# A change to a kernel

A Trainium2 kernel in raw Bass. Each change is traced through the code before it is run; then its result is given, and at the end why.

## The inputs

From the reference program:

~~~python
D_MODEL = 1024
BATCH = 1
SEQ = 256
DEPTH = 2
DEC_BATCH = 8
DEC_SEQ = 8
PAST_LEN = 256
PAGE_SIZE = 128
N_META = 16
N_A_LAYERS = DEPTH // 2
N_B_LAYERS = DEPTH - N_A_LAYERS
RWKV_HEAD = 64
RWKV_HEADS = D_MODEL // RWKV_HEAD
DECAY_LORA = 64
AAA_LORA = 64
GATE_LORA = 128
LNX_EPS = 64e-5
DIFF_HEAD = 64
DIFF_HEADS = D_MODEL // (2 * DIFF_HEAD)
QK_WIDTH = 2 * DIFF_HEADS * DIFF_HEAD
V_WIDTH = DIFF_HEADS * 2 * DIFF_HEAD
Q_BLOCK = 128
SUBLN_EPS = 1e-5
N_EXPERTS = 16
N_GROUPS = 4
EXPERTS_PER_GROUP = N_EXPERTS // N_GROUPS
TOPK_GROUPS = 1
TOP_K = 2
D_EXPERT = 512
LN_EPS = 1e-5
DEEPNORM_ALPHA = (2 * DEPTH) ** 0.25
DEEPNORM_BETA = (8 * DEPTH) ** -0.25
kernel_name = 'yoco_rwkv7_diffattn_grouped_moe_step'
~~~

The reference program's inputs, by name, type and shape:

~~~text
x_prompt: float32 [1, 256, 1024]
x_sample: float32 [8, 8, 1024]
cache_k: float32 [20, 128, 16, 64]
cache_v: float32 [20, 128, 8, 128]
page_table: int32 [8, 2]
state_wkv: float32 [8, 1, 16, 64, 64]
state_shift: float32 [8, 1, 1024]
meta_tokens: float32 [16, 1024]
rwkv_mix: float32 [1, 6, 1024]
rwkv_w_rkv: float32 [1, 3, 1024, 1024]
rwkv_decay_w0: float32 [1, 1024]
rwkv_decay_w1: float32 [1, 1024, 64]
rwkv_decay_w2: float32 [1, 64, 1024]
rwkv_a_w0: float32 [1, 1024]
rwkv_a_w1: float32 [1, 1024, 64]
rwkv_a_w2: float32 [1, 64, 1024]
rwkv_g_w1: float32 [1, 1024, 128]
rwkv_g_w2: float32 [1, 128, 1024]
rwkv_kk_ka: float32 [1, 2, 1024]
rwkv_r_k: float32 [1, 16, 64]
rwkv_lnx: float32 [1, 2, 1024]
rwkv_w_out: float32 [1, 1024, 1024]
w_kv_shared: float32 [1024, 2048]
diff_w_q: float32 [1, 1024, 1024]
diff_lambda: float32 [1, 4, 64]
diff_subln: float32 [1, 128]
diff_w_out: float32 [1, 1024, 1024]
router_w: float32 [1024, 16]
router_b: float32 [16]
moe_w_gate: float32 [2, 16, 1024, 512]
moe_w_up: float32 [2, 16, 1024, 512]
moe_w_down: float32 [2, 16, 512, 1024]
post_ln: float32 [2, 2, 2, 1024]
~~~

## The kernel

This version passes the check below. Parts that the changes do not touch are left out, as marked.

~~~python
from contextlib import ExitStack
import math
import numpy as np
import concourse.bass as bass
from concourse import mybir
ALU = mybir.AluOpType
ACT = mybir.ActivationFunctionType
AX = mybir.AxisListType.X
F32 = mybir.dt.float32
I32 = mybir.dt.int32
U32 = mybir.dt.uint32
FR = mybir.dt.float32r
P = 128
D = 1024
NC = D // P
# ... lines 16 to 19 left out
T = TP + TS
H, N = 16, 64
C = 64
NFULL = TP // C
ORDER = [(TP, TS)] + [(C * i, min(C, TP - C * i)) for i in range(NFULL + 1)]
NCH = len(ORDER)
LEVELS = [3] + [max(w - 1, 1).bit_length() for _, w in ORDER[1:]]
# ... lines 27 to 41 left out
LI = 0.8 - 0.6 * math.exp(-0.3)
# ... lines 43 to 47 left out
ARENA = 53168
SLOT, NSLOT = 4096, 6
# ... lines 50 to 61 stand in the diff
    "sub_act": (("sl_sq", 8), ("sl_s", 1)),
}
# ... lines 64 to 71 left out
def after(stage, n):
    return n + (SHARED[stage][1] if stage in SHARED else 0)
# ... lines 74 to 112 left out
    at, out = {}, []
    n = 0
    for k, v in parts.items():
        at[k] = (n, v.shape[1])
# ... lines 117 to 119 left out
def build(nc, I, O, const, at):
    ctx = ExitStack()
    with ctx:
        sems = {}
        def S(name):
            name = SHARED.get(name, (name, 0))[0]
            if name not in sems:
                sems[name] = ctx.enter_context(nc.semaphore(name))
            return sems[name]
        A = ctx.enter_context(nc.sbuf_tensor("arena", [P, ARENA], F32))
        ps = ctx.enter_context(nc.psum_tensor("ps", [P, 8, 512], F32))
# ... lines 131 to 134 left out
        def cut(n, where=None):
            if where is not None:
                return A[:, where:where + n]
            v = A[:, top[0]:top[0] + n]
            top[0] += n
            assert top[0] <= ARENA, top
            return v
        cut(NSLOT * SLOT)
        def slot_no(n):
            for first in (L_MOE0, L_MOE1):
# ... lines 145 to 151 stand in the diff
        def w_in(n):
            return slot(n).rearrange("p (k n) -> p k n", k=NC)
        def w_down(n):
            return slot(n).rearrange("p (k n) -> p k n", k=NF)
        def landed(n, half=0):
            loads = [m for m in range(n + 1) if slot_no(m) == slot_no(n)]
            if half:
                loads = [m for m in loads if L_MOE0 <= m < L_KV or m >= L_MOE1]
            return 16 * len(loads)
# ... lines 161 to 174 left out
        ident, ones, bones = cst("ident"), cst("ones"), cst("bones")
        eps_ln, eps_lnx = common[:, at["eps"][0]:at["eps"][0] + 1], common[:, at["eps"][0] + 1:at["eps"][0] + 2]
        mixv = [par[:, 8 * i:8 * i + 8] for i in range(6)]
        dw0, aw0, kk0, ka, rkv_, lnx0, lnx1 = [par[:, 48 + 8 * i:56 + 8 * i] for i in range(7)]
# ... lines 179 to 183 left out
        base = top[0]
        seventh = base + 7 * NC * T
        rT, kT_, vT_, sgT, T1, T2, T3 = [chan(cut(NC * T)) for _ in range(7)]
        lora0 = top[0]
# ... lines 188 to 191 left out
        gw2 = cut(1024)
        hg = cut(T)
# ... lines 194 to 208 left out
        KK, BB, VV = vT_, T1, T2
# ... lines 210 to 212 left out
        RAV = [cut(NC * 192, o).rearrange("p (c n) -> p c n", c=NC) for o in (2 * SLOT + 2560, 0, 1536)]
        SAV = [cut(1024, o).rearrange("p (h n) -> p h n", h=H) for o in (3 * SLOT, 3072)]
        BKt = [cut(1024, o).rearrange("p (c n) -> p c n", c=NC) for o in (3 * SLOT + 1024, 5 * SLOT + 2048)]
        GH = [cut(2048, o).rearrange("p (h n) -> p h n", h=H) for o in (3 * SLOT + 2048, SLOT + 1440)]
        DEC = [cut(8, SLOT + 3488 + 8 * i) for i in range(3)]
        DECS = cut(64, SLOT + 3512).rearrange("p (c b) -> p c b", c=NC)
        ST = cut(512, 5 * SLOT + 3072).rearrange("p (c n) -> p c n", c=NC)
        STS = cut(4096, 4 * SLOT).rearrange("p (c b n) -> p c b n", c=NC, b=SB)
        NAT = [cut(1024, 3 * SLOT + 1024 * i) for i in range(4)]
# ... lines 222 to 228 stand in the diff
                for t in range(3)] for i, part in enumerate(("hi", "lo"))]
        SQ = A[:, base + NC * T + 5 * D:base + NC * T + 6 * D]
# ... lines 231 to 289 left out
        rows_at, norm_at = base + 5 * NC * T + 2 * D, base + 5 * NC * T + 2 * D + 1280
# ... lines 291 to 305 left out
        st4 = [cut(8) for _ in range(2)]
# ... lines 307 to 315 stand in the diff
                    for i, part in enumerate(("hi", "lo"))]
        lora_at = base + 7 * NC * T
# ... lines 318 to 324 left out
        rx_lo_ = [split_at(f"rx_lo{i}", half, base + (4 + i) * NC * T) for i in range(3)]
        def rx_part(i, h, c):
# ... lines 327 to 338 stand in the diff
            return v
# ... lines 340 to 345 left out
        def inverse_at(k, level, hf):
            return sum(2 * n for n in LEVELS[:k]) + 2 * level + hf + 1
# ... lines 348 to 356 left out
        def overflow(eng, l, who, block, before, after_all, start=None):
# ... lines 358 to 385 left out
        def parts(s):
            if s < len(TURNS) - 1:
# ... lines 388 to 393 stand in the diff
                return
            eng.wait_ge(sem, value)
        @block.sync
        def _(sp):
            prime(sp, "sp")
            def load(n, src):
                sp.dma_start(w_in(n) if src.shape[0] == D else w_down(n),
                             src.rearrange("(k p) n -> p k n", p=P)).then_inc(S(f"w_full{slot_no(n)}"), 16)
            def ld(dst, src, name):
                sp.dma_start(dst, src).then_inc(S(name), 16)
# ... lines 404 to 410 left out
            for i, w in enumerate((1, 0, 2)):
                for j in range(2):
                    if 2 * i + j == 5:
# ... lines 414 to 424 stand in the diff
                    src = (wg, wu, wd)[k][bass.ds(expert, 1)].rearrange("a (p k) n -> p (a k n)", p=P)
                    sp.dma_start(slot(n)[:, half], src[:, half]).then_inc(sem, 16)
                def more_blocks():
                    sp.wait_ge(S("route_ready"), layer + 1)
                    def before():
                        sp.wait_ge(S("down_mm"), 2 * (PAIRS * (layer + 1) - 1))
# ... lines 431 to 437 left out
                def free(i, half):
                    if i == NSLOT:
                        if half == 0:
                            sp.wait_ge(S("tile_mm"), 3 * (layer + 1))
                    elif i > NSLOT:
                        j, k = (i - NSLOT - 1) // 6, (i - NSLOT - 1) % 6 // 2
                        sp.wait_ge(S(("gate_mm", "up_mm", "down_mm")[k]), 2 * (PAIRS * layer + j) + 1 + half)
# ... lines 445 to 450 stand in the diff
                            sp.wait_ge(S("s_av"), UNITS - SB + max((5, 6, 8, 7)[0 if i < 2 else 2:i + 1]))
                        if layer == 1 and i >= 4:
                            sp.wait_ge(S("pw_lo"), 40)
                for j in range(PAIRS):
                    for k in range(3):
                        if j == PAIRS - 1 and k == 1:
                            more_blocks()
                        for e, half in ((0, 0), (1, 0), (0, 1), (1, 1)) if j == 0 or (j, k) == (PAIRS - 1, 2) else ((0, 0), (0, 1), (1, 0), (1, 1)):
                            i = 6 * j + 2 * k + e
                            if j == PAIRS - 1 and k == 2:
                                free(i, 1)
                                cols = slice(512 * half, 512 * half + 512)
# ... lines 463 to 493 left out
        def _(pool):
            def ld(dst, src, name):
                pool.dma_start(dst, src).then_inc(S(name), 16)
# ... lines 497 to 526 left out
            for bp in range(4):
                pool.wait_ge(S("wkvs_ready"), after("wkvs_ready", 2 * (bp + 1)))
                for e in range(2):
                    pool.dma_start(O["new_wkv_sample"][2 * bp + e, 0].rearrange("h i j -> i h j"),
# ... lines 531 to 546 stand in the diff
            def remainder(l):
                pool.wait_ge(S("xtm_hi"), 3 * l + 1)
# ... lines 549 to 554 stand in the diff
            pool.wait_ge(S("ln_x"), 6)
            ld(aconst, cd[:, aconst0:aconst0 + nA], "in_aconst")
# ... lines 557 to 559 left out
            pool.wait_ge(S("proj_mm"), 8)
# ... lines 561 to 581 left out
            pool.wait_ge(S("proj_mm"), 12)
            past(0)
            pool.wait_ge(S("proj_mm"), 16)
            past(1)
            rows_out("k", "ktm_ready", KTM)
# ... lines 587 to 593 stand in the diff
                past(b)
            pool.wait_ge(S("z2_ready"), after("z2_ready", 8))
# ... lines 596 to 610 left out
        def _(pe):
            prime(pe, "pe")
            def mm(out, lhsT, rhs, start=True, stop=True):
                return pe.matmul(out, lhsT, rhs, start=start, stop=stop)
# ... lines 615 to 651 left out
                    m = mm(ps[tiles[c % 4], 5, 0:T], rc("heads")[:, 32 * c:32 * c + 32], KK[:, c, :], c < 4, c >= 4)
# ... lines 653 to 754 left out
            def right_sides(k):
                if k == NCH - 1:
                    pe.wait_ge(S("o_ready"), k - 1)
                else:
                    pe.wait_ge(S("gh_ready"), 4 * (k + 1) + 1)
                if k == 0:
                    pe.wait_ge(S("qs_ready"), after("qs_ready", 2))
                wait(pe, S("st_ready"), k - 1)
                for c in range(NC):
                    for q in QH:
                        if k == 0:
                            m = mm(ps[q, 4, 64 * c:64 * c + 64], QS[q, c, 1, :], ident[q, q])
                        else:
                            m = mm(ps[q, 4, 64 * c:64 * c + 64], RAV[k % 3][q, c, 64:128], ST[q, c, :])
                m.then_inc(S("u_mm"), 1)
# ... lines 770 to 780 left out
            def outcome(k):
                pe.wait_ge(S("sa_ready"), 2 * k + 2)
                if k:
                    for c in range(NC):
                        for q in QH:
                            mm(ps[q, 4, 64 * c:64 * c + 64], ST[q, c, :], RAV[k % 3][q, c, 0:64], c == 0, False)
                for c in range(NC):
# ... lines 788 to 799 stand in the diff
                    pe.wait_ge(S("os_ready"), 1)
                    pe.wait_ge(S("mv_ready"), 2)
# ... lines 802 to 824 left out
            for k in range(NCH):
# ... lines 826 to 828 left out
                for lv in range(1, LEVELS[k]):
# ... lines 830 to 838 left out
                    for hf in range(2):
# ... lines 840 to 846 left out
                        for c in range(4 * hf, 4 * hf + 4):
                            for q in QH:
                                m = mm(ps[q, 2 + hf, 256 + 64 * (c % 4):320 + 64 * (c % 4)], XI[q, c, :], YI[q, c, :])
# ... lines 850 to 893 stand in the diff
                    pe.wait_ge(S("px_hi"), x0 + k + 1)
# ... lines 895 to 900 stand in the diff
                        if k == NC - 1:
# ... lines 902 to 910 stand in the diff
                t0, n = KTILE[t]
# ... lines 912 to 1062 left out
            def experts(l, n0):
# ... lines 1064 to 1113 left out
                for j in range(PAIRS):
                    if j == PAIRS - 1:
# ... lines 1116 to 1121 left out
                            pe.wait_ge(*over("o_y", NOV * (l + 1) - 1, 1))
                            pe.wait_ge(*over("o_add", NOV * (l + 1) - 1, 6))
# ... lines 1124 to 1130 stand in the diff
                for c in range(NC):
                    m = pe.transpose(ps[:, c, t0:t0 + n], YT[0:n, t, P * c:P * c + P], ident[0:n, 0:n])
# ... lines 1133 to 1261 left out
            turn_out(UNITS - 1)
# ... lines 1263 to 1275 stand in the diff
        def _(act):
            prime(act, "act")
            def f(out, in_, func, **k):
                return act.activation(out, in_, func, **k)
            def copy(out, in_):
                return act.copy(out, in_)
            def ld(dst, src, name):
                act.dma_start(dst, src).then_inc(S(name), 16)
            cd = I["const"]
# ... lines 1285 to 1337 left out
            def solved(k):
                for hp in range(2):
                    act.wait_ge(S("sa_mm"), k + 1)
                    copy(SAV[k % 2].rearrange("p (c e) n -> p e c n", e=2)[0:64, hp],
                         ps[0:64, 6 + hp, :].rearrange("p (c n) -> p c n", c=NC)).then_inc(S("sa_ready"), 1)
            def outcome(k):
                t0, w = ORDER[k]
                act.wait_ge(S("o_mm"), k + 1)
                copy(T3[:, :, t0:t0 + w], bank(4).rearrange("p (c t) -> p c t", c=NC)[:, :, 0:w]).then_inc(S("o_ready"), 1)
# ... lines 1347 to 1393 left out
            for n in range(24):
# ... lines 1395 to 1420 left out
                if n >= 21 and n < 23:
# ... lines 1422 to 1436 stand in the diff
                f(SQ[0:n], YT[0:n, t, :], ACT.Square, bias=lsum[1][0:n, t:t + 1], accum_out=lsum[2][0:n, t:t + 1])
# ... lines 1438 to 1440 left out
            def more_block(l, n):
                act.wait_ge(*over("o_gather", n, 1))
                for c in range(NC):
                    m = f(oXg[:, c, :], ps[:, c // 4, P * (c % 4):P * (c % 4) + P], ACT.Identity,
                          scale=turn_gb[l][0][:, c:c + 1], bias=turn_gb[l][1][:, c:c + 1])
# ... lines 1446 to 1455 left out
            def gathered(q, i):
                act.wait_ge(S("xg_mm"), 4 * q + i + 1)
                for c in (2 * i, 2 * i + 1):
                    m = f(Xg[q % 2][:, c, :], ps[:, i % 2, QUAD * (c % 2):QUAD * (c % 2) + QUAD], ACT.Identity,
                          scale=turn_gb[q // 4][0][:, c:c + 1], bias=turn_gb[q // 4][1][:, c:c + 1])
                m.then_inc(S("xga_ready"), 1)
            def pair(l, j):
# ... lines 1463 to 1476 left out
                for hf in range(2):
                    act.wait_ge(S("down_mm"), 2 * g + 2 if j < PAIRS - 1 else 2 * g + 1 + hf)
# ... lines 1479 to 1484 stand in the diff
                t0, n = TOK[t]
                act.wait_ge(S("nt_mm"), 14 * l + 2 * t + 1)
                copy(XNT[:, 0:4, t0:t0 + n], ps[:, 2 * t, 0:4 * n].rearrange("p (c n) -> p c n", c=4)).then_inc(S("nt_a"), 1)
# ... lines 1488 to 1510 left out
            def pw_hi(co):
                n = L_KV + co // 4
                if co % 4 == 0:
                    act.wait_ge(S(f"w_full{slot_no(n)}"), landed(n))
                wait(act, S("proj_mm"), co - 1)
# ... lines 1516 to 1539 stand in the diff
            pw_hi(0)
# ... lines 1541 to 1607 left out
            for i in range(UNITS):
# ... lines 1609 to 1619 left out
                copy(OB[i % 2], bank(6, 256)).then_inc(S("ob_ready"), 1)
            act.wait_ge(S("s_oev"), UNITS)
# ... lines 1622 to 1628 stand in the diff
            wide_hi(1, 1, L_DO, 1)
            for c in range(NC):
                act.wait_ge(S("z2_ready"), after("z2_ready", c + 1))
# ... lines 1632 to 1638 left out
        def _(dve):
            prime(dve, "dve")
            tt, tsc, stt, cp = dve.tensor_tensor, dve.tensor_scalar, dve.scalar_tensor_tensor, dve.tensor_copy
# ... lines 1642 to 1725 left out
            def right_sides(k):
                dve.wait_ge(S("u_mm"), k + 1)
# ... lines 1728 to 1737 stand in the diff
                tt(T3[:, :, TP:T], bank(4).rearrange("p (c t) -> p c t", c=NC), QS[:, :, 0, :], ALU.add).then_inc(S("os_ready"), 1)
            def sample_state(b):
                dve.wait_ge(S("ss_mm"), after("ss_mm", b + 1))
# ... lines 1741 to 1744 left out
            def chunk(k):
# ... lines 1746 to 1760 left out
                for lv in range(1, LEVELS[k]):
                    if k == 1 and lv == 3:
                        sample_outcome()
# ... lines 1764 to 1769 stand in the diff
                        if lv < LEVELS[k] - 1:
                            dve.copy_predicated(XI[:, h4, :], level("low", lv, 4), half(2 + hf, 0))
                        dve.copy_predicated(XU[k % 2][:, h4, :], level("up", lv, 4), half(2 + hf, 256)).then_inc(S("inv_ready"), 1)
# ... lines 1773 to 1779 left out
                    if k + 1 < NCH:
                        if k == 0:
                            for part in ((0,), (1, 2))[lv - 1]:
# ... lines 1783 to 1790 stand in the diff
                if c == 1:
# ... lines 1792 to 1828 left out
            dve.drain().then_inc(S("prep_ready"), 1)
# ... lines 1830 to 1859 stand in the diff
                tt(lo, w_in(L_KV + co // 4)[:, :, P * (co % 4):P * (co % 4) + P], hi.bitcast(F32), ALU.subtract
                   ).then_inc(S("pw_lo"), 1)
            def wide_lo(place, m0, n0, k):
                dve.wait_ge(S("pw_hi"), m0 + k + 1)
                hi, lo = [v[:, :].rearrange("p (s n) -> p s n", s=2) for v in PW[2 * place][k % 2]]
                tt(lo, wide(n0, k), hi.bitcast(F32), ALU.subtract).then_inc(S("pw_lo"), 1)
# ... lines 1866 to 1883 stand in the diff
                tsc(lsum[1][0:n, t:t + 1], lsum[0][0:n, 2 * t:2 * t + 1], lsum[0][0:n, 2 * t + 1:2 * t + 2], -1.0 / D,
# ... lines 1885 to 2170 left out
            for i in range(UNITS):
# ... lines 2172 to 2192 left out
                if 2 <= i + 1 < UNITS:
# ... lines 2194 to 2202 stand in the diff
                    stt(aOT[:, c, :], aOT[:, c, :], subv, bank(6 + c % 2, T), ALU.mult, ALU.mult).then_inc(S("z2_ready"), 1)
# ... lines 2204 to 2226 left out
def kernel(**inputs):
# ... lines 2228 to 2231 left out
    const, at = constants()
    arrays, I, O = {"in_const": const}, {}, {}
    for name in _INS:
        arrays["in_" + name] = _np.ascontiguousarray(inputs[name])
    for key, a in arrays.items():
        I[key[3:]] = nc.dram_tensor(key, a.shape, mybir.dt.from_np(a.dtype), kind="ExternalInput").ap()
    for name, shape in _OUTS:
        O[name] = nc.dram_tensor("out_" + name, shape, F32, kind="ExternalOutput").ap()
# ... lines 2240 to 2242 left out
~~~

## The check

Each version is built for the chip and then run in the instruction-level simulator with its race detector on. The run must end, and the outputs must be finite and agree with the reference within bounds. A version can fail by a data race, a semaphore race, a deadlock, NaN or inf, wrong values, a read of memory that it has not written, or a refusal by the build. The simulator fills memory that was never written with NaN and refuses most reads of bytes that still belong to an earlier tile. The race detector takes semaphore waits and drains, with what follows from them, as order. Queue order serves between TensorE's matmuls and transposes, except in the row-tile case below; on another engine it does not order a compute instruction's write after an earlier compute instruction's read, whatever the distance. It also counts as data races, when nothing orders them, two engines on one PSUM bank and 32-partition quadrant, reads included; two matmuls from different row tiles of one tiling mode into one bank and quadrant; and two Pool instructions in which different Q7 cores both read or both write the same 16 partitions, the cores being counted from each operand's start partition. A wait on an engine's compute instruction covers its earlier compute instructions. Most reads of SBUF or PSUM bytes last written under another tensor's name are refused, padding included.

## Change 1, to the kernel above

~~~diff
--- before.py
+++ after.py
@@ -50,12 +50,14 @@
 L_RKV, L_WO, L_MOE0, L_KV, L_Q, L_DO, L_MOE1 = 0, 6, 8, 56, 60, 62, 64
 CHAINS = {
     "stage_mm": (("xt_mm", 6), ("par_mm", 1), ("lora_mm", 1), ("kks_mm", 1), ("gl_mm", 1), ("kk_mm", 8), ("lz_mm", 16),
-                 ("nat_in_mm", 8), ("qs_mm", 2), ("ss_mm", 8), ("wkvs_mm", 8), ("wkvp_mm", 1), ("gn_mm", 8), ("gn_vm", 1),
-                 ("bn_mm", 8), ("gr_mm", 8), ("g_mm", 8)),
+                 ("nat_in_mm", 8), ("qs_mm", 2), ("ss_mm", 8), ("wkvs_mm", 8), ("g_mm", 2), ("ma_mm", 4), ("bn_mm", 2),
+                 ("va_mm", 1), ("mb_mm", 2), ("bt_mm", 4), ("vb_mm", 1), ("gu_mm", 2), ("gr_mm", 2), ("gv_mm", 2),
+                 ("gx_mm", 10), ("wkvp_mm", 1)),
     "stage_act": (("xt_half", 3), ("lora_ev", 1), ("kks_ev", 1), ("gl_ev", 1), ("lz_ev", 16), ("nat_ev", 8), ("qs_ready", 2),
-                  ("savb_ready", 8), ("wkvs_ready", 8), ("wkvp_ready", 1), ("gn_sq", 8), ("gn_s", 1)),
-    "stage_dve": (("mix_ready", 48), ("kk_scale", 1), ("kk_ready", 8), ("past_ready", 1), ("rkr_ready", 8),
-                  ("gn_c", 8), ("gr_ready", 1), ("bn_ev", 8), ("gr_ev", 8), ("z_ready", 8)),
+                  ("savb_ready", 8), ("wkvs_ready", 8), ("gate_ev", 2), ("sq_a", 4), ("sd_a", 1), ("sq_b", 2), ("bt_ev", 1), ("sd_b", 1),
+                  ("bu_ev", 3), ("gu_ev", 2), ("gv_ev", 2), ("wkvp_ready", 1)),
+    "stage_dve": (("mix_ready", 48), ("kk_scale", 1), ("kk_ready", 8), ("past_ready", 1), ("rkr_ready", 1),
+                  ("gn_a", 4), ("bn_ev", 2), ("gn_b", 2), ("gr_ready", 1), ("z_ready", 8)),
     "kv_mm": (("ktr_mm", 8), ("vtr_mm", 8), ("sl_mm", 1), ("sr_mm", 8)),
     "kv_dve": (("ktm_ready", 8), ("vtm_ready", 8), ("sr_ready", 1), ("z2_ready", 8)),
     "stage_pool": (("diff_ready", 1), ("first_lo0", 1), ("q_zero", 1), ("first_lo1", 1)),
@@ -145,7 +147,7 @@
                 if first <= n < first + 6 * PAIRS:
                     i = (n - first) % (NSLOT + 1)
                     return NSLOT if i == NSLOT else (first + i) % NSLOT
-            return 0 if n == 5 else n % NSLOT
+            return {5: 0, L_WO: 4, L_WO + 1: 0}.get(n, n % NSLOT)
         def slot(n):
             o = seventh if slot_no(n) == NSLOT else slot_no(n) * SLOT
             return A[:, o:o + SLOT]
@@ -222,7 +224,7 @@
         OUTS = [cut(1024, 5 * SLOT + 1024 * i) for i in range(2)]
         QS = OUTS[0].rearrange("p (c w t) -> p c w t", c=NC, w=2)
         SAVB = [OUTS[1 - i].rearrange("p (h n) -> p h n", h=H) for i in range(2)]
-        QW = cut(1024, lora0)[0:64, :].rearrange("p (c n) -> p c n", c=NC)
+        QW = cut(1024, base + 2 * NC * T)[0:64, :].rearrange("p (c n) -> p c n", c=NC)
         GB = A[:, base:base + 2 * D].rearrange("p (k n) -> p k n", k=2)
         SG = [nc.alloc_sbuf_tensor_at("sg0", [P, T], FR, offset=arena_at + 4 * (base + 2 * D))[:, :]]
         XTM = [[nc.alloc_sbuf_tensor_at(f"xtm_{part}{t}", [P, D], FR, offset=arena_at + 4 * (base + NC * T + D * (3 * i + t)))[:, :]
@@ -307,9 +309,13 @@
         aSQ = chan(cut(NC * T, KV0))
         rows0 = at["rows"][0]
         nN = const.shape[1] - rows0
-        nconst = [cut(nN, o) for o in (2 * SLOT + 1024, rows_at)]
+        nconst = cut(nN, rows_at)
         assert nN <= 1280
-        norm16 = [cut(T, o)[0:H, :] for o in (2 * SLOT + 1024 + nN, norm_at)]
+        norm16 = cut(T, norm_at)[0:H, :]
+        heads0 = at["heads"][0]
+        assert at["headspread"][0] == heads0 + 256
+        gconst = cut(512, 2 * SLOT + 1024)
+        gnorm = cut(T, 2 * SLOT + 1536)
         def split_at(name, n, where):
             assert where % 8 == 0
             return [nc.alloc_sbuf_tensor_at(f"{name}_{part}", [P, n], FR, offset=arena_at + 4 * (where + i * n))
@@ -327,12 +333,12 @@
             return (rx_lo_[i] if h else rx_hi_)[c // 4][:, T * (c % 4):T * (c % 4) + T]
         def x_part(place, h, c):
             return PX[place][c // 4][h][:, T * (c % 4):T * (c % 4) + T]
-        def sum_rows(i, name, c):
+        def sum_rows(name, c):
             o = at[name][0] - rows0 + H * c
-            return nconst[i][:, o:o + H]
-        def spread(i, c):
+            return nconst[:, o:o + H]
+        def spread(c):
             o = at["spread"][0] - rows0 + P * c
-            return nconst[i][0:H, o:o + P]
+            return nconst[0:H, o:o + P]
         def bank(b, n=512):
             return ps[:, b, 0:n]
         def heads(v):
@@ -388,6 +394,9 @@
                 return [(t, hf) for t in range(3) for hf in range(2)]
             return [(t, hf) for hf in range(2) for t in range(3)]
         def wide(n, k):
+            if n == L_WO:
+                o = slot_no(n + k // 4) * SLOT + D * (k % 4)
+                return A[:, o:o + D].rearrange("p (s n) -> p s n", s=2)
             return A[:, slot_no(n) * SLOT:slot_no(n) * SLOT + 2 * SLOT].rearrange("p (s k n) -> p s k n", s=2, k=NC)[:, :, k, :]
         def wait(eng, sem, value):
             if isinstance(value, int) and value <= 0:
@@ -414,11 +423,16 @@
                         sp.wait_ge(S("rkv_mm"), 4)
                     load(L_RKV + 2 * i + j, wrkv[w][:, 512 * j:512 * j + 512])
             wout = I["rwkv_w_out"][0]
-            sp.wait_ge(S("out_wkvp"), 32)
+            for h in range(2):
+                if h == 0:
+                    sp.wait_ge(S("wkvs_mm"), after("wkvs_mm", 8))
+                else:
+                    sp.wait_ge(S("st_mm"), NCH - 1)
+                n = slot_no(L_WO + h)
+                sp.dma_start(w_down(L_WO + h), wout[512 * h:512 * h + 512, :].rearrange("(k p) n -> p k n", p=P)
+                             ).then_inc(S(f"w_full{n}"), 16)
             sp.wait_ge(S("out_wkvs0"), 64)
             sp.wait_ge(S("out_wkvs1"), 64)
-            load(L_WO, wout[:, 0:512])
-            load(L_WO + 1, wout[:, 512:1024])
             def experts(layer, n0):
                 wg, wu, wd = I["moe_w_gate"][layer], I["moe_w_up"][layer], I["moe_w_down"][layer]
                 def fetch(n, expert, k, sem, half=slice(0, SLOT)):
@@ -445,6 +459,10 @@
                     elif half == 0:
                         if layer == 0 and i == 0:
                             sp.wait_ge(S("z_ready"), after("z_ready", 8))
+                        if layer == 0 and i == 2:
+                            sp.wait_ge(S("pw_lo"), 4)
+                        if layer == 0 and i == 3:
+                            sp.wait_ge(S("wkvp_mm"), after("wkvp_mm", 1))
                         if layer == 0 and i >= 4:
                             sp.wait_ge(S("pw_lo"), 8)
                         if layer == 1 and i < 4:
@@ -531,16 +549,11 @@
                                    OUTS[bp % 2][64 * e:64 * e + 64, :].rearrange("p (h j) -> p h j", h=H)
                                    ).then_inc(S(f"out_wkvs{bp % 2}"), 16)
             pool.wait_ge(S("gh_mm"), 2 * NCH)
-            ld(nconst[0], cd[:, rows0:rows0 + nN], "in_rows")
-            pool.wait_ge(S("wkvp_ready"), after("wkvp_ready", 1))
-            for hp in range(2):
-                pool.dma_start(O["new_wkv_prompt"][0, 0].rearrange("(c e) i j -> e i c j", e=2)[hp],
-                               QW[:, :, 64 * hp:64 * hp + 64]).then_inc(S("out_wkvp"), 16)
+            ld(gconst, cd[:, heads0:heads0 + 512], "in_rows")
             def gains(l, j):
                 ld(GB, I["post_ln"][l, j].unsqueeze(0).to_broadcast([P, 2, D]), "in_rest")
-            pool.wait_ge(S("bn_ev"), after("bn_ev", 8))
+            pool.wait_ge(S("z_ready"), after("z_ready", 8))
             gains(0, 0)
-            pool.wait_ge(S("z_ready"), after("z_ready", 8))
             ld(mconst, cd[:, mconst0:mconst0 + nM], "in_mconst")
             ld(rw, I["router_w"].rearrange("(c p) n -> p c n", p=P), "in_mconst")
             ld(rbB, I["router_b"].unsqueeze(0).to_broadcast([P, E_]), "in_mconst")
@@ -549,6 +562,10 @@
                 lo, hi = [XTM[h][0].rearrange("t (k p) -> t p k", k=NC) for h in (1, 0)]
                 pool.tensor_tensor(lo, YT[:, 0, :].rearrange("t (p k) -> t p k", k=NC), hi.bitcast(F32), ALU.subtract
                                    ).then_inc(S(f"first_lo{l}"), 1)
+            pool.wait_ge(S("wkvp_ready"), after("wkvp_ready", 1))
+            for hp in range(2):
+                pool.dma_start(O["new_wkv_prompt"][0, 0].rearrange("(c e) i j -> e i c j", e=2)[hp],
+                               QW[:, :, 64 * hp:64 * hp + 64]).then_inc(S("out_wkvp"), 16)
             remainder(0)
             pool.wait_ge(S("sc_mm"), added(0, 2, 6))
             gains(0, 1)
@@ -587,7 +604,7 @@
             pool.wait_ge(S("proj_mm"), 24)
             past(2)
             past(3)
-            ld(nconst[1], cd[:, rows0:rows0 + nN], "in_rows")
+            ld(nconst, cd[:, rows0:rows0 + nN], "in_rows")
             rows_out("v", "vtm_ready", VTM)
             for b in range(4, SB):
                 pool.wait_ge(S("s_av"), UNITS - SB + b - 3)
@@ -788,12 +805,14 @@
                     for hp, q in enumerate(QH):
                         m = mm(ps[q, 4, 64 * c:64 * c + 64], SAV[k % 2][:, 2 * c + hp, :], GH[k % 2][:, 2 * c + hp, 0:64], k == 0, k == 0 or c == NC - 1)
                 m.then_inc(S("o_mm"), 1)
-                if k:
-                    pe.wait_ge(S("mv_ready"), min(k + 2, NCH))
-                    for c in range(NC):
-                        for hp, q in enumerate(QH):
-                            m = mm(ps[q, 5, 64 * c:64 * c + 64], BKt[k % 2][:, c, q], SAV[k % 2][:, 2 * c + hp, :])
-                    m.then_inc(S("st_mm"), 1)
+                if 0 < k < NCH - 1:
+                    new_state(k)
+            def new_state(k):
+                pe.wait_ge(S("mv_ready"), min(k + 2, NCH))
+                for c in range(NC):
+                    for hp, q in enumerate(QH):
+                        m = mm(ps[q, 5, 64 * c:64 * c + 64], BKt[k % 2][:, c, q], SAV[k % 2][:, 2 * c + hp, :])
+                m.then_inc(S("st_mm"), 1)
             def sample_state(b):
                 pe.wait_ge(S("savb_ready"), after("savb_ready", b + 1))
                 if b == 0:
@@ -850,44 +869,89 @@
                         m.then_inc(S("xu_mm"), 1)
                     if lv == 1:
                         past_values(k)
+            def gate(c, b, name):
+                if c == 0:
+                    pe.wait_ge(S("in_lora2"), 48)
+                mm(bank(b, T), gw2[:, P * c:P * c + P], hg).then_inc(S(name), 1)
+            def early_means(i, b):
+                for c in (2 * i, 2 * i + 1):
+                    m = mm(ps[:, b, 256 * (c % 2):256 * (c % 2) + 256], bones, T3[:, c, 0:256])
+                m.then_inc(S("ma_mm"), 1)
+            def bonus(c, b, name):
+                mm(bank(b, T), bones, rT[:, c, :]).then_inc(S(name), 1)
+            def variances(c, cols):
+                return mm(ps[tiles[c % 4], 6, cols], gconst[:, 32 * c:32 * c + 32], vT_[:, c, cols], c < 4, c >= 4)
+            def deviations(c, b, name):
+                q = tiles[c % 4]
+                mm(bank(b, T), gconst[q, 256 + P * (c // 4):256 + P * (c // 4) + P], gnorm[q, :]).then_inc(S(name), 1)
+            gate(0, 0, "g_mm")
+            gate(1, 1, "g_mm")
             right_sides(NCH - 1)
+            pe.wait_ge(S("inv_ready"), inverse_at(NCH - 1, LEVELS[NCH - 1] - 1, 1))
+            early_means(0, 2)
+            early_means(1, 3)
             solve(NCH - 1)
+            for i in range(2):
+                pe.wait_ge(S("gate_ev"), after("gate_ev", i + 1))
+                early_means(2 + i, i)
+            pe.wait_ge(S("rkr_ready"), after("rkr_ready", 1))
+            for i in range(2):
+                pe.wait_ge(S("gn_a"), after("gn_a", i + 1))
+                bonus(i, 2 + i, "bn_mm")
             outcome(NCH - 1)
-            pe.wait_ge(S("st_ready"), NCH - 1)
-            for c in range(NC):
-                m = mm(ps[0:64, 6 + c // 4, P * (c % 4):P * (c % 4) + P], ST[:, c, :], ident)
-            m.then_inc(S("wkvp_mm"), 1)
-            pe.wait_ge(S("o_ready"), NCH - 1)
-            for c in range(NC):
-                if c >= 4:
-                    pe.wait_ge(S("gn_c"), after("gn_c", c - 3))
-                mm(bank(c % 4, T), bones, T3[:, c, :]).then_inc(S("gn_mm"), 1)
             pe.wait_ge(S("in_rows"), 16)
             for c in range(NC):
-                pe.wait_ge(S("gn_sq"), after("gn_sq", c + 1))
-                m = mm(ps[0:H, 4, 0:T], sum_rows(0, "rows", c), T1[:, c, :], c == 0, c == NC - 1)
-            m.then_inc(S("gn_vm"), 1)
+                if c % 2 == 0:
+                    pe.wait_ge(S("sq_a"), after("sq_a", c // 2 + 1))
+                m = variances(c, slice(0, 256))
+            m.then_inc(S("va_mm"), 1)
+            pe.wait_ge(S("o_ready"), NCH - 1)
+            pe.wait_ge(S("os_ready"), 1)
+            for j, b in enumerate((4, 7)):
+                for c in range(4):
+                    m = mm(ps[:, b, 80 * c:80 * c + 80], bones, T3[:, 4 * j + c, 256:T])
+                m.then_inc(S("mb_mm"), 1)
+            for i in range(2):
+                pe.wait_ge(S("gn_a"), after("gn_a", 3 + i))
+                bonus(2 + i, i, "bt_mm")
+            for i in range(2):
+                pe.wait_ge(S("bn_ev"), after("bn_ev", i + 1))
+                bonus(4 + i, 2 + i, "bt_mm")
+            pe.wait_ge(S("sd_a"), after("sd_a", 1))
             for c in range(NC):
-                pe.wait_ge(S("rkr_ready"), after("rkr_ready", c + 1))
-                pe.wait_ge(*((S("gn_c"), after("gn_c", c + 5)) if c < 4 else (S("bn_ev"), after("bn_ev", c - 3))))
-                mm(bank(c % 4, T), bones, rT[:, c, :]).then_inc(S("bn_mm"), 1)
+                if c % 4 == 0:
+                    pe.wait_ge(S("sq_b"), after("sq_b", c // 4 + 1))
+                m = variances(c, slice(256, T))
+            m.then_inc(S("vb_mm"), 1)
+            pe.wait_ge(S("bt_ev"), after("bt_ev", 1))
+            gate(2, 0, "gu_mm")
+            new_state(NCH - 1)
+            pe.wait_ge(S("bu_ev"), after("bu_ev", 1))
+            bonus(6, 1, "gu_mm")
             pe.wait_ge(S("gr_ready"), after("gr_ready", 1))
-            pe.wait_ge(S("wkvp_ready"), after("wkvp_ready", 1))
-            for c in range(NC):
-                if c >= 4:
-                    pe.wait_ge(S("gr_ev"), after("gr_ev", c - 3))
-                mm(bank(4 + c % 4, T), spread(0, c), norm16[0]).then_inc(S("gr_mm"), 1)
-            def gate(c):
-                if c >= 2:
-                    pe.wait_ge(S("z_ready"), after("z_ready", c - 1))
-                else:
-                    pe.wait_ge(S("gr_ev"), after("gr_ev", 7 + c))
-                if c == 0:
-                    pe.wait_ge(S("in_lora2"), 48)
-                mm(bank(6 + c % 2, T), gw2[:, P * c:P * c + P], hg).then_inc(S("g_mm"), 1)
+            for c in range(2):
+                deviations(c, 6 + c, "gr_mm")
+            pe.wait_ge(S("bu_ev"), after("bu_ev", 2))
+            bonus(7, 2, "gv_mm")
+            pe.wait_ge(S("bu_ev"), after("bu_ev", 3))
+            gate(3, 3, "gv_mm")
+            def norm_and_gate(k):
+                if k == 0:
+                    for c in (2, 3):
+                        pe.wait_ge(S("z_ready"), after("z_ready", c - 1))
+                        deviations(c, 4 + c, "gx_mm")
+                elif 0 < k < 5:
+                    c = k + 3
+                    pe.wait_ge(S("z_ready"), after("z_ready", 4 if c == 4 else c))
+                    deviations(c, 6, "gx_mm")
+                    gate(c, 7, "gx_mm")
+                elif k == 5:
+                    pe.wait_ge(S("z_ready"), after("z_ready", 8))
+                    for c in range(NC):
+                        m = mm(ps[0:64, 6 + c // 4, P * (c % 4):P * (c % 4) + P], ST[:, c, :], ident)
+                    m.then_inc(S("wkvp_mm"), 1)
             def out_proj(place, m0, x0, aside):
-                for c in range(4):
-                    aside(c)
+                aside(-1)
                 for k in range(NC):
                     pe.wait_ge(S("pw_hi"), m0 + k + 1)
                     pe.wait_ge(S("pw_lo"), m0 + k + 1)
@@ -895,6 +959,12 @@
                     pe.wait_ge(S("px_lo"), x0 + k + 1)
                     for t, (t0, n) in enumerate(TOK):
                         x = [x_part(place, h, k)[:, t0:t0 + n] for h in range(2)]
+                        if place == 0 and k == 0:
+                            if t < 2:
+                                name = ("gu_ev", "gv_ev")[t]
+                                pe.wait_ge(S(name), after(name, 2))
+                            else:
+                                pe.wait_ge(S("st_ready"), NCH - 1)
                         for hf in range(2):
                             w = [PW[2 * place][k % 2][h][:, 512 * hf:512 * hf + 512] for h in range(2)]
                             m = three(ps[0:n, 2 * t + hf, :], x, w, k == 0, k == NC - 1)
@@ -902,9 +972,7 @@
                             m.then_inc(S("tile_mm"), 1)
                     if k < NC - 1:
                         m.then_inc(S("step_mm"), 1)
-                    if k < 2:
-                        for c in (4 + 2 * k, 5 + 2 * k):
-                            aside(c)
+                    aside(k)
             def rows_of(g):
                 X, name, j = (aKT, "ktr_mm", g) if g < 8 else (aVT, "vtr_mm", g - 8)
                 t, hf = j // 2, j % 2
@@ -1124,7 +1192,7 @@
                         overflow(pe, l, "pe", lambda i, b, n: more_block(n0, n), before, after_all)
                     pair(l, n0, j)
                 scatter(l, len(TURNS) - 1)
-            out_proj(0, 0, 0, gate)
+            out_proj(0, 0, 0, norm_and_gate)
             experts(0, L_MOE0)
             for t, (t0, n) in enumerate(TOK):
                 pe.wait_ge(S("ln_x"), 3 + t + 1)
@@ -1263,13 +1331,14 @@
             pe.wait_ge(S("in_rows"), 32)
             for c in range(NC):
                 pe.wait_ge(S("sl_sq"), after("sl_sq", c + 1))
-                m = mm(ps[0:H, 0, 0:T], sum_rows(1, "rows2", c), aSQ[:, c, :], c == 0, c == NC - 1)
+                m = mm(ps[0:H, 0, 0:T], sum_rows("rows2", c), aSQ[:, c, :], c == 0, c == NC - 1)
             m.then_inc(S("sl_mm"), 1)
             pe.wait_ge(S("sr_ready"), after("sr_ready", 1))
-            def scale(c):
-                if c >= 2:
-                    pe.wait_ge(S("z2_ready"), after("z2_ready", c - 1))
-                mm(bank(6 + c % 2, T), spread(1, c), norm16[1]).then_inc(S("sr_mm"), 1)
+            def scale(k):
+                for c in {-1: range(4), 0: (4, 5), 1: (6, 7)}.get(k, ()):
+                    if c >= 2:
+                        pe.wait_ge(S("z2_ready"), after("z2_ready", c - 1))
+                    mm(bank(6 + c % 2, T), spread(c), norm16).then_inc(S("sr_mm"), 1)
             out_proj(1, 32, 16, scale)
             experts(1, L_MOE1)
         @block.scalar
@@ -1422,15 +1491,6 @@
                     factors(0, n - 21)
             for k in range(NCH):
                 chunk(k)
-            solved(NCH - 1)
-            outcome(NCH - 1)
-            act.wait_ge(S("wkvp_mm"), after("wkvp_mm", 1))
-            copy(QW.rearrange("p c n -> p (c n)"), ps[0:64, 6:8, :].rearrange("p b n -> p (b n)")).then_inc(S("wkvp_ready"), 1)
-            for c in range(NC):
-                act.wait_ge(S("gn_c"), after("gn_c", c + 1))
-                f(T1[:, c, :], sgT[:, c, :], ACT.Square).then_inc(S("gn_sq"), 1)
-            act.wait_ge(S("gn_vm"), after("gn_vm", 1))
-            f(norm16[0], ps[0:H, 4, 0:T], ACT.Sqrt, scale=1.0 / N, bias=eps_lnx[0:H]).then_inc(S("gn_s"), 1)
             def spread_of(i, t):
                 n = TOK[t][1]
                 act.wait_ge(S("ln_m"), 3 * i + t + 1)
@@ -1479,6 +1539,8 @@
                     f(YY[ROWS[j]][0][:, 512 * hf:512 * hf + 512], bank(4 + hf), ACT.Identity, scale=gsl).then_inc(S("yh_ready"), 1)
             def normed_copy(l, t):
                 n = TOK[t][1]
+                if l == 0 and t == 0:
+                    act.wait_ge(S("out_wkvp"), 32)
                 f(XTM[0][t][0:n, :].rearrange("t (k p) -> t p k", k=NC), YT[0:n, t, :].rearrange("t (p k) -> t p k", k=NC),
                   ACT.Copy).then_inc(S("xtm_hi"), 1)
             def turned_copy(l, t):
@@ -1516,24 +1578,59 @@
                 f(PW[1][co % 2][0][:, :].rearrange("p (k n) -> p k n", k=NC),
                   w_in(n)[:, :, P * (co % 4):P * (co % 4) + P], ACT.Copy).then_inc(S("pw_hi"), 1)
             def wide_hi(place, l, n0, k):
-                if k == 0:
+                if n0 == L_WO and k % 4 == 0:
+                    n = n0 + k // 4
+                    act.wait_ge(S(f"w_full{slot_no(n)}"), landed(n))
+                if n0 == L_DO and k == 0:
                     for n in (n0, n0 + 1):
                         act.wait_ge(S(f"w_full{slot_no(n)}"), landed(n))
-                    if l:
-                        act.wait_ge(S("proj_mm"), 24)
+                    act.wait_ge(S("proj_mm"), 24)
                 wait(act, S("step_mm"), 7 * l + k - 1 if k >= 2 else 0)
                 f(PW[2 * place][k % 2][0][:, :].rearrange("p (s n) -> p s n", s=2), wide(n0, k), ACT.Copy).then_inc(S("pw_hi"), 1)
             def px_hi(place, X, c):
                 f(x_part(place, 0, c), X[:, c, :], ACT.Copy).then_inc(S("px_hi"), 1)
+            act.wait_ge(S("ops_ready"), NCH)
+            f(DECS[:, 0, 0:1], eps_lnx, ACT.Sqrt)
+            for c in range(2):
+                act.wait_ge(S("g_mm"), after("g_mm", c + 1))
+                copy(T1[:, c, :], bank(c, T)).then_inc(S("gate_ev"), 1)
             wide_hi(0, 0, L_WO, 0)
-            wide_hi(0, 0, L_WO, 1)
-            for c in range(NC):
+            solved(NCH - 1)
+            for i in range(4):
+                act.wait_ge(S("gn_a"), after("gn_a", i + 1))
+                f(vT_[:, 2 * i:2 * i + 2, 0:256], sgT[:, 2 * i:2 * i + 2, 0:256], ACT.Square).then_inc(S("sq_a"), 1)
+            outcome(NCH - 1)
+            act.wait_ge(S("va_mm"), after("va_mm", 1))
+            f(gnorm[:, 0:256], ps[:, 6, 0:256], ACT.Sqrt, scale=1.0 / N, bias=eps_lnx).then_inc(S("sd_a"), 1)
+            for j in range(2):
+                act.wait_ge(S("gn_b"), after("gn_b", j + 1))
+                f(vT_[:, 4 * j:4 * j + 4, 256:T], sgT[:, 4 * j:4 * j + 4, 256:T], ACT.Square).then_inc(S("sq_b"), 1)
+            act.wait_ge(S("bt_mm"), after("bt_mm", 1))
+            copy(rT[:, 2, :], bank(0, T)).then_inc(S("bt_ev"), 1)
+            act.wait_ge(S("vb_mm"), after("vb_mm", 1))
+            f(gnorm[:, 256:T], ps[:, 6, 256:T], ACT.Sqrt, scale=1.0 / N, bias=eps_lnx).then_inc(S("sd_b"), 1)
+            for i in range(3):
+                act.wait_ge(S("bt_mm"), after("bt_mm", i + 2))
+                copy(rT[:, 3 + i, :], bank(1 + i, T)).then_inc(S("bu_ev"), 1)
+            act.wait_ge(S("gu_mm"), after("gu_mm", 1))
+            copy(T1[:, 2, :], bank(0, T)).then_inc(S("gu_ev"), 1)
+            act.wait_ge(S("gu_mm"), after("gu_mm", 2))
+            copy(rT[:, 6, :], bank(1, T)).then_inc(S("gu_ev"), 1)
+            for c in range(2):
                 act.wait_ge(S("z_ready"), after("z_ready", c + 1))
                 px_hi(0, T3, c)
-                if c == 3:
-                    wide_hi(0, 0, L_WO, 2)
-            for k in range(3, NC):
-                wide_hi(0, 0, L_WO, k)
+                if c == 0:
+                    act.wait_ge(S("gv_mm"), after("gv_mm", 1))
+                    copy(rT[:, 7, :], bank(2, T)).then_inc(S("gv_ev"), 1)
+                    act.wait_ge(S("gv_mm"), after("gv_mm", 2))
+                    copy(T1[:, 3, :], bank(3, T)).then_inc(S("gv_ev"), 1)
+            wide_hi(0, 0, L_WO, 1)
+            for c in range(2, NC):
+                wide_hi(0, 0, L_WO, c)
+                act.wait_ge(S("z_ready"), after("z_ready", c + 1))
+                px_hi(0, T3, c)
+            act.wait_ge(S("wkvp_mm"), after("wkvp_mm", 1))
+            copy(QW.rearrange("p c n -> p (c n)"), ps[0:64, 6:8, :].rearrange("p b n -> p (b n)")).then_inc(S("wkvp_ready"), 1)
             experts(0, L_MOE0)
             for t in range(3):
                 spread_of(1, t)
@@ -1622,7 +1719,7 @@
             for c in range(NC):
                 f(aSQ[:, c, :], aOT[:, c, :], ACT.Square).then_inc(S("sl_sq"), 1)
             act.wait_ge(S("sl_mm"), after("sl_mm", 1))
-            f(norm16[1], ps[0:H, 0, 0:T], ACT.Sqrt, scale=1.0 / P, bias=eps_ln[0:H]).then_inc(S("sl_s"), 1)
+            f(norm16, ps[0:H, 0, 0:T], ACT.Sqrt, scale=1.0 / P, bias=eps_ln[0:H]).then_inc(S("sl_s"), 1)
             act.wait_ge(S("out_ktm"), 64)
             act.wait_ge(S("out_vtm"), 64)
             wide_hi(1, 1, L_DO, 0)
@@ -1728,10 +1825,14 @@
                 dve.wait_ge(S("mv_ready"), k + 1)
                 tt(U.rearrange("p c n -> p (c n)"), bank(4), MV[k % 2].rearrange("p c n -> p (c n)"), ALU.add).then_inc(S("u_ready"), 1)
             def outcome(k):
+                state_sum(k)
+                dve.drain()
+                state_decay(k)
+            def state_sum(k):
                 dve.wait_ge(S("st_mm"), k)
+                tt(ST, bank(5).rearrange("p (c n) -> p c n", c=NC), ST, ALU.add)
+            def state_decay(k):
                 dve.wait_ge(S("dec_ready"), k + 1)
-                tt(ST, bank(5).rearrange("p (c n) -> p c n", c=NC), ST, ALU.add)
-                dve.drain()
                 tt(ST, ST, DEC[k % 3].unsqueeze(2).to_broadcast([P, NC, 64]), ALU.mult).then_inc(S("st_ready"), 1)
             def sample_outcome():
                 dve.wait_ge(S("o_mm"), 1)
@@ -1764,6 +1865,8 @@
                     if k == 1 and lv >= 4:
                         for b in range(4 * (lv - 4), 4 * (lv - 4) + 4):
                             sample_state(b)
+                    if k == NCH - 1 and lv == 3:
+                        outcome(k - 1)
                     for hf in range(2):
                         h4 = slice(4 * hf, 4 * hf + 4)
                         dve.wait_ge(S("xu_mm"), product_at(k, lv, hf))
@@ -1783,8 +1886,12 @@
                                 operands(k + 1, part)
                         elif lv in (1, 3, 4):
                             operands(k + 1, lv - (lv > 1) - 1)
-                    if lv == 3 and k >= 2:
+                    if lv == 3 and 2 <= k < NCH - 1:
                         outcome(k - 1)
+                    if k == NCH - 1 and lv == 2:
+                        for c in range(NC):
+                            m = stt(rT[:, c, :], rT[:, c, :], rkv_[:, c:c + 1], kT_[:, c, :], ALU.mult, ALU.mult)
+                        m.then_inc(S("rkr_ready"), 1)
             mix(0, (0, 1))
             rw_lo(0)
             for c in range(NC):
@@ -1830,30 +1937,6 @@
             dve.wait_ge(S("prep_ready"), 2)
             for k in range(NCH):
                 chunk(k)
-            right_sides(NCH - 1)
-            outcome(NCH - 1)
-            tt(rT, rT, kT_, ALU.mult)
-            dve.drain()
-            for c in range(NC):
-                tsc(rT[:, c, :], rT[:, c, :], rkv_[:, c:c + 1], None, ALU.mult).then_inc(S("rkr_ready"), 1)
-            for c in range(NC):
-                dve.wait_ge(S("gn_mm"), after("gn_mm", c + 1))
-                stt(sgT[:, c, :], bank(c % 4, T), -1.0 / N, T3[:, c, :], ALU.mult, ALU.add).then_inc(S("gn_c"), 1)
-            dve.wait_ge(S("gn_s"), after("gn_s", 1))
-            dve.reciprocal(norm16[0], norm16[0]).then_inc(S("gr_ready"), 1)
-            for c in range(NC):
-                dve.wait_ge(S("bn_mm"), after("bn_mm", c + 1))
-                tt(T2[:, c, :], bank(c % 4, T), VV[:, c, :], ALU.mult).then_inc(S("bn_ev"), 1)
-            dve.drain()
-            for c in range(NC):
-                tsc(T2[:, c, :], T2[:, c, :], lnx1[:, c:c + 1], None, ALU.add)
-            for c in range(NC):
-                dve.wait_ge(S("gr_mm"), after("gr_mm", c + 1))
-                tt(sgT[:, c, :], sgT[:, c, :], bank(4 + c % 4, T), ALU.mult).then_inc(S("gr_ev"), 1)
-            dve.drain()
-            for c in range(NC):
-                stt(sgT[:, c, :], sgT[:, c, :], lnx0[:, c:c + 1], T2[:, c, :], ALU.mult, ALU.add)
-            dve.drain()
             def pw_lo(co):
                 dve.wait_ge(S("pw_hi"), 8 + co + 1)
                 hi, lo = [v[:, :].rearrange("p (k n) -> p k n", k=NC) for v in PW[1][co % 2]]
@@ -1866,18 +1949,62 @@
             def px_lo(place, X, x0, c):
                 dve.wait_ge(S("px_hi"), x0 + c + 1)
                 tt(x_part(place, 1, c), X[:, c, :], x_part(place, 0, c).bitcast(F32), ALU.subtract).then_inc(S("px_lo"), 1)
-            for c in range(NC + 1):
-                if c < NC:
-                    dve.wait_ge(S("g_mm"), after("g_mm", c + 1))
-                    tt(T3[:, c, :], sgT[:, c, :], bank(6 + c % 2, T), ALU.mult).then_inc(S("z_ready"), 1)
+            def bonus(c):
+                if c >= 2:
+                    name, n = {2: ("bt_ev", 1), 6: ("gu_ev", 2), 7: ("gv_ev", 1)}.get(c, ("bu_ev", c - 2))
+                    dve.wait_ge(S(name), after(name, n))
+                    tt(T2[:, c, :], rT[:, c, :], VV[:, c, :], ALU.mult)
+            def gated(c):
+                bonus(c)
                 if c < 2:
-                    wide_lo(0, 0, L_WO, c)
-                if c:
-                    px_lo(0, T3, 0, c - 1)
-                if c == 4:
-                    wide_lo(0, 0, L_WO, 2)
-            for k in range(3, NC):
-                wide_lo(0, 0, L_WO, k)
+                    dve.wait_ge(S("gr_mm"), after("gr_mm", c + 1))
+                elif c < 4:
+                    dve.wait_ge(S("gx_mm"), after("gx_mm", c - 1))
+                else:
+                    dve.wait_ge(S("gx_mm"), after("gx_mm", 2 * c - 5))
+                stt(sgT[:, c, :], sgT[:, c, :], lnx0[:, c:c + 1], bank(6 if c >= 4 else 6 + c % 2, T), ALU.mult, ALU.mult)
+                dve.drain()
+                stt(sgT[:, c, :], sgT[:, c, :], lnx1[:, c:c + 1], T2[:, c, :], ALU.add, ALU.add)
+                dve.drain()
+                if c < 4:
+                    name, n = (("gate_ev", 1), ("gate_ev", 2), ("gu_ev", 1), ("gv_ev", 2))[c]
+                    dve.wait_ge(S(name), after(name, n))
+                    x = T1[:, c, :]
+                else:
+                    dve.wait_ge(S("gx_mm"), after("gx_mm", 2 * c - 4))
+                    x = bank(7, T)
+                tt(T3[:, c, :], sgT[:, c, :], x, ALU.mult).then_inc(S("z_ready"), 1)
+            right_sides(NCH - 1)
+            for i in range(4):
+                two = slice(2 * i, 2 * i + 2)
+                dve.wait_ge(S("ma_mm"), after("ma_mm", i + 1))
+                stt(sgT[:, two, 0:256], bank((2, 3, 0, 1)[i]).rearrange("p (c n) -> p c n", c=2), -1.0 / N,
+                    T3[:, two, 0:256], ALU.mult, ALU.add).then_inc(S("gn_a"), 1)
+            for c in range(2):
+                dve.wait_ge(S("bn_mm"), after("bn_mm", c + 1))
+                tt(T2[:, c, :], bank(2 + c, T), VV[:, c, :], ALU.mult).then_inc(S("bn_ev"), 1)
+            wide_lo(0, 0, L_WO, 0)
+            for j in range(2):
+                four_ = slice(4 * j, 4 * j + 4)
+                dve.wait_ge(S("mb_mm"), after("mb_mm", j + 1))
+                stt(sgT[:, four_, 256:T], bank((4, 7)[j], 320).rearrange("p (c n) -> p c n", c=4), -1.0 / N,
+                    T3[:, four_, 256:T], ALU.mult, ALU.add).then_inc(S("gn_b"), 1)
+            dve.wait_ge(S("sd_a"), after("sd_a", 1))
+            dve.reciprocal(gnorm[:, 0:256], gnorm[:, 0:256])
+            dve.wait_ge(S("sd_b"), after("sd_b", 1))
+            dve.reciprocal(gnorm[:, 256:T], gnorm[:, 256:T])
+            dve.drain().then_inc(S("gr_ready"), 1)
+            gated(0)
+            state_sum(NCH - 1)
+            px_lo(0, T3, 0, 0)
+            state_decay(NCH - 1)
+            gated(1)
+            px_lo(0, T3, 0, 1)
+            wide_lo(0, 0, L_WO, 1)
+            for c in range(2, NC):
+                gated(c)
+                wide_lo(0, 0, L_WO, c)
+                px_lo(0, T3, 0, c)
             def total(i, t):
                 n = TOK[t][1]
                 dve.drain()
@@ -2194,9 +2321,9 @@
                     unit_max(i + 1)
             unit_out(UNITS - 1)
             dve.wait_ge(S("sl_s"), after("sl_s", 1))
-            dve.reciprocal(norm16[1], norm16[1])
+            dve.reciprocal(norm16, norm16)
             dve.drain()
-            tsc(norm16[1], norm16[1], 1.0 - LI, None, ALU.mult).then_inc(S("sr_ready"), 1)
+            tsc(norm16, norm16, 1.0 - LI, None, ALU.mult).then_inc(S("sr_ready"), 1)
             for c in range(NC + 1):
                 if c < NC:
                     dve.wait_ge(S("sr_mm"), after("sr_mm", c + 1))
~~~

### Trace

1. Hunks in order.
   - CHAINS: new orders for stage_mm, stage_act and stage_dve.
   - slot_no: L_WO goes to slot 4, L_WO+1 to slot 0.
   - QW moves from lora0 to base+2·NC·T (the vT_ region).
   - nconst and norm16 become single; gconst and gnorm stand at 2·SLOT+1024 and 2·SLOT+1536.
   - sum_rows and spread lose an index; wide gets an L_WO form.
   - sp: w_out is loaded in row halves, with new frees for i = 2 and 3.
   - pool: loads gconst, gains(0,0) waits for z_ready 8, and the wkvp DMA comes later.
   - pe: new_state is split off; gates, means, bonuses, variances and deviations use banks 0–4, 6 and 7; norm_and_gate runs inside out_proj.
   - act: early gates, squares, square roots, evacuations, px_hi/wide_hi order.
   - dve: outcome is split into state_sum and state_decay, rkr moves into the last chunk, and gated(c) replaces the old tail.

2. Sizes. With TP = 272 and TS = 64, T = 336. ORDER has six entries, so NCH = 6, and the last chunk is (256, 16) with LEVELS = 4, hence lv = 1, 2, 3. The lv == 2 and lv == 3 branches of k = 5 are both reached. Columns 256:T are 80, and four of them make 320, inside one bank.

3. Do the chains match program order?
   - PE issues g 2, ma 2+2, bn 2, va 1, mb 2, bt 4, vb 1, gu 2 (gate 2, bonus 6), gr 2, gv 2, gx 10, wkvp 1, in the listed order.
   - ACT issues gate 2, sq_a 4, sd_a, sq_b 2, bt, sd_b, bu 3, gu 2, gv 2, wkvp_ready.
   - DVE issues rkr 1, gn_a 4, bn_ev 2, gn_b 2, gr 1, z 8.
   All three agree.

4. Slots. landed(6) counts m = 4, 6, giving 32; landed(7) counts m = 0, 5, 7, giving 48. Slot 4 held STS, and the load waits for wkvs_mm 8. Slot 0 holds RAV[1], RAV[2] and SAV[1]; the load waits for `st_mm` 5, which new_state(5), the last SAV[1] reader, raises. Expert loads: slot 2 waits for z_ready 8 (gconst and gnorm are finished), slot 4 for pw_lo 4, slot 5 for wkvp_mm (ST read), slot 0 for pw_lo 8. The slot 1 load follows z_ready 8, so DEC and the ACT write to DECS are past. No fault here.

5. Do early means read finished T3? right_sides(5) waits for o_ready 4, which is chunks 1 to 4, columns 0:256. Banks 2 and 3 are released by inverse_at(5, 3, 1), banks 0 and 1 by gate_ev 1 and 2. Whether gate(0, 0) and gate(1, 1) find banks 0 and 1 free depends on left-out lines.

6. Bank walk.
   - bonus(0,2) and bonus(1,3) wait for gn_a 1 and 2.
   - Variances in bank 6 follow sa_ready 12 inside outcome(5).
   - mb uses banks 4 and 7, after o_ready 5 and sa_ready.
   - bonus 2, 3 reuse banks 0, 1 after gn_a 3, 4; bonus 4, 5 reuse banks 2, 3 after bn_ev 1, 2.
   - vb writes bank 6 after sd_a. Its start flag clears only bits, and columns 0:256 take no further accumulation.
   - gate 2 waits for bt_ev, bonus 6 for bu_ev 1, bonus 7 for bu_ev 2, gate 3 for bu_ev 3.
   - out_proj k = 0: gu_ev 2 frees banks 0, 1; gv_ev 2 frees 2, 3; st_ready 5 frees 5, and gn_b freed 4.

7. Could deviations from different row tiles meet? Tiles 0 and 1 go to banks 6 and 7. Tile 2 enters bank 6 after z_ready 1, and tile 3 enters bank 7 after z_ready 2. From c = 4 each waits for z_ready c. The operands are gconst[q] and gnorm[q] in the same quadrant, so they are legal.

8. Is there a cycle? gx counts are 1, 2 for c = 2, 3, then 3, 4 up to 9, 10; DVE waits for c−1, 2c−5 and 2c−4, which match. A middle trip: aside(2) needs z_ready 5 from gated(4), which needs gx 3, 4 from aside(1). The DVE's preceding wide_lo(3) needs pw_hi 4, hence step_mm 2, raised by k = 1. Last: aside(5) needs z_ready 8, gated(7) needs gx 10 from aside(4), and wide_lo(6) needs step_mm 5 from k = 4. This closes without a cycle.

9. Overwrites in rT, T1, T2. ACT writes rT[2..7] only after the matmul that read each. GB over rT follows z_ready 8, after every bonus read. T1 = BB is written after ops_ready NCH and g_mm. gnorm is reciprocated, then `dve.drain().then_inc(S("gr_ready"), 1)`. In gated, a drain stands between each dependent pair on sgT. QW overlaps XTM[0][2] and XTM[1][0]; normed_copy(0, 0) waits for out_wkvp 32. PX and PW addresses are in left-out lines.

10. The split outcome. Before the change the sum on ST, `dve.drain()`, then the multiply on ST. For k < 5, outcome keeps the drain. The last state is now:
    `state_sum(NCH - 1)`, `px_lo(0, T3, 0, 0)`, `state_decay(NCH - 1)`.
    state_sum reads and writes ST; state_decay reads and writes the same 512 columns. Is anything between them an order? px_lo waits for px_hi 1. ACT raises that after z_ready 1, which is the last instruction of gated(0), before state_sum. state_decay waits for dec_ready 6, a decay factor, and no printed line ties it to the sum. px_lo holds no drain, and gated(0)'s drains all come before the sum.

11. What does that mean for ST? The Trainium skill, in "VectorE: DVE Perf Modes", says that the pipeline flush after an operation does not make a same-engine read after write safe, though it measured one intervening operation as enough. So px_lo may cover stale data on silicon. The check is stricter about the other half: off TensorE, queue order does not order a write after an earlier read at any distance. state_decay's write of ST follows state_sum's read of ST with neither wait nor drain. The next wait involving later DVE work comes only after the write. The pair stays unordered.

12. Other same-engine pairs. px_lo(0) reads T3[0], written before its z_ready, and waits for px_hi, which follows z_ready 1; ordered. rkr's in-place write follows xu_mm waits that cover earlier operand reads. bonus writes T2[c] over VV in one instruction. wide_lo's buffers turn over through step_mm. Nothing further appears.

13. Weighing. Waits, chain counts, banks and slots hold together as far as printed. The one place where an order was removed is ST in the last state update, and it lies on every schedule. The forecast is a data race on ST between state_sum and state_decay. The doubt is whether an intervening instruction is accepted for this in-place pair.

Verdict before the run: it fails with a data race (chance of passing: 42 in 100).

### Result

The version failed with a data race.

~~~text
RaceCondition: Single-core race (core 0)
READ(arena) without proper synchronization with prior op WRITE(arena) which is DVE instruction #396, but this READ is only synchronized with DVE instructions through #395.
Prior Instruction I-11474 : DVE TensorTensor wait:S[st_mm]>=5 out=[dt.float32@arena_set+23552:[[53168, 128], [1, 512]]] in=[dt.float32@ps_set+2560:[[4096, 128], [1, 512]], dt.float32@arena_set+23552:[[53168, 128], [1, 512]]] op=AluOpType.add 
Current Instruction I-11478 : DVE TensorTensor wait:S[dec_ready]>=6 out=[dt.float32@arena_set+23552:[[53168, 128], [1, 512]]] in=[dt.float32@arena_set+23552:[[53168, 128], [1, 512]], dt.float32@arena_set+7600:[[53168, 128], [1, 8], [0, 64]]] op=AluOpType.mult  update:S[st_ready]++1
~~~

## Trying a fix

Steps 10 and 11 found this fault: the prior instruction is the last `state_sum`, with `st_mm` >= 5, and the current one is `state_decay`, with `dec_ready` >= 6, both on the 512 columns of `ST`. The message reports the read after the write. A drain between them orders both halves.

~~~diff
--- before.py
+++ after.py
@@ -1998,4 +1998,5 @@
             state_sum(NCH - 1)
             px_lo(0, T3, 0, 0)
+            dve.drain()
             state_decay(NCH - 1)
             gated(1)
~~~

The drain follows `px_lo(0, T3, 0, 0)` and completes the sum before the multiply reads or writes `ST`, as in `outcome` for the earlier chunks. It adds no semaphore, count or space, and the `px_hi` wait before it does not depend on `st_ready`, so no cycle arises. The risk is a second fault later on, in the gated tail, the output projection or the moved `QW` region, whose addresses rest partly on left-out lines. Chance of passing: 82 in 100.

The patched version passed the check.

The run confirms that one drain orders the pair on `ST` and that no further fault appears in the simulator; the patched version was not run on a chip. The patch cures the fault. It keeps `px_lo` between the sum and its drain, and the drain waits for the sum and for `px_lo`. The printed code shows no second place to mend.

## Why change 1 failed

The deciding rule is that of the check: queue order on the DVE does not count, so a semaphore wait or a drain must stand between the sum and the multiply. Before the change `outcome` held that drain for every chunk, the last one included.

On a chip harm is unclear. The skill page on VectorE measured stale same-engine reads between consecutive operations, and found one intervening operation enough in the cases tried. `px_lo` is such an operation, but this pair was not run on silicon.

The trace in hindsight. Step 10 decided it: it holds, and shows that neither `px_lo`'s wait nor the drains of gated(0) cover the sum.

Step 11 is right that the write after the read is unordered, but its sentence "The check is stricter about the other half" does not hold for this pair. The message reports the read after the write, so the intervening `px_lo` does not satisfy the check for that half either. This also settles the doubt of step 13.

The counts recomputed (landed 32 and 48, st_mm 5, gx 3 to 10, step_mm 2 and 5) hold.

Step 5 left banks 0 and 1 before the first gates to unprinted lines, and step 9 left the addresses of PX and PW. The patched version's pass shows no race there in the simulator.

To carry over. When a function holding a write, a drain and a dependent operation on the same buffer is split so that other work can go between, check that a drain or a covering wait still stands between the halves. An intervening DVE instruction, or a wait on an event raised before the write, gives the check no order.
